# A change to a kernel

A Trainium2 kernel in raw Bass. Each change is traced through the code before it is run; then its result is given, and at the end why.

## The inputs

From the reference program:

~~~python
D_MODEL = 1024
BATCH = 1
SEQ = 128
DEPTH = 1
DEC_BATCH = 1
DEC_SEQ = 1024
PAST_LEN = 256
GRID_W = 64
MIX_WIDTH = D_MODEL
POOL_WIDTH = MIX_WIDTH // 4
POOL_WINDOWS = (2, 4, 8, 16)
N_POOL_GROUPS = len(POOL_WINDOWS)
POOL_GROUP = POOL_WIDTH // N_POOL_GROUPS
NA_WIDTH = MIX_WIDTH // 2
NA_HEAD_DIM = 64
NA_HEADS = NA_WIDTH // NA_HEAD_DIM
NA_ROWS = 8
NA_COLS = 16
Q_BLOCK = 128
DN_WIDTH = MIX_WIDTH - POOL_WIDTH - NA_WIDTH
DN_HEAD_DIM = 64
DN_HEADS = DN_WIDTH // DN_HEAD_DIM
DN_CONV = 4
DN_CHUNK = 64
N_EXPERTS = 16
N_EXPERT_GROUPS = 4
EXPERTS_PER_GROUP = N_EXPERTS // N_EXPERT_GROUPS
TOP_K = 2
D_EXPERT = 512
IN_SIZES = (POOL_WIDTH, NA_WIDTH, NA_WIDTH, NA_WIDTH, 3 * DN_WIDTH, DN_WIDTH, 2 * DN_HEADS, 2 * DN_HEADS)
IN_WIDTH = sum(IN_SIZES)
EPS = 1e-6
F32 = jnp.float32
kernel_name = 'hybrid_pool_natten_deltanet_moe_diffusion_step'
~~~

The reference program's inputs, by name, type and shape:

~~~text
x_prompt: float32 [1, 128, 1024]
x_sample: float32 [1, 1024, 1024]
cache_na_k: float32 [1, 1, 8, 256, 64]
cache_na_v: float32 [1, 1, 8, 256, 64]
state_dn: float32 [1, 1, 2, 4, 64, 64]
c: float32 [1, 1024]
c_ctx: float32 [1024]
norm1_g: float32 [1, 1024]
norm2_g: float32 [1, 1024]
w_ada: float32 [1, 1024, 6144]
b_ada: float32 [1, 6144]
w_in: float32 [1, 1024, 2832]
w_out: float32 [1, 1024, 1024]
w_pool: float32 [1, 4, 64, 64]
pool_scale: float32 [1, 256]
q_norm_g: float32 [1, 64]
k_norm_g: float32 [1, 64]
rpb: float32 [1, 8, 15, 31]
dn_conv_w: float32 [1, 4, 768]
dn_a_log: float32 [1, 2, 4]
dn_dt_bias: float32 [1, 2, 4]
dn_norm_g: float32 [1, 64]
w_router: float32 [1024, 16]
b_router: float32 [16]
w_gate: float32 [1, 16, 1024, 512]
w_up: float32 [1, 16, 1024, 512]
w_down: float32 [1, 16, 512, 1024]
~~~

## The kernel

This version passes the check below. Parts that the changes do not touch are left out, as marked.

~~~python
import concourse.bass as bass
from concourse import mybir
F32 = mybir.dt.float32
U32 = mybir.dt.uint32
F32R = mybir.dt.float32r
ALU = mybir.AluOpType
ACT = mybir.ActivationFunctionType
AX = mybir.AxisListType
P = 128
D = 1024
KD = D // P
CTX, LAT = 128, 1024
N_TOK = CTX + LAT
NT = N_TOK // P
POOL_W, NA_W, DN_W = 256, 512, 256
HEAD = 64
NA_H, DN_H = NA_W // HEAD, DN_W // HEAD
IN_W = POOL_W + 3 * NA_W + 3 * DN_W + DN_W + 4 * DN_H
PAST = 256
N_EXP, GRP, TOP = 16, 4, 2
# ... lines 21 to 26 left out
RPB_ROW = RPB_REP * RPB_W
POOL_PAD = 8
POOL_CTX = POOL_PAD
POOL_LAT = POOL_CTX + CTX + POOL_PAD
POOL_ROW = POOL_LAT + LAT + POOL_PAD
CONV_CTX = 1
CONV_LAT = CONV_CTX + CTX + 2 + 1
CONV_ROW = CONV_LAT + LAT + 2
CAP = 256
UNITS = 6
UNIT_X, UNIT_H = 7, 6
OVER = (2 * N_TOK - 2 * CAP) // P
SLOTS = N_EXP * CAP + OVER * P
COL_POOL = 0
COL_Q = COL_POOL + POOL_W
COL_K = COL_Q + NA_W
COL_V = COL_K + NA_W
COL_DN = COL_V + NA_W
COL_Z = COL_DN + 3 * DN_W
# ... lines 46 to 49 left out
for _name, _n in (("ident", P), ("tri_f", P), ("tri_b", P), ("block", P), ("strict_f", P), ("strict_b", P),
                  ("level_f", 6 * P), ("level_b", 6 * P), ("colmask", GRID), ("before", P), ("ones", P),
                  ("grid16", 16), ("token", NT), ("over_id", OVER)):
# ... lines 53 to 58 stand in the diff
    base = (nc.sbuf_base + 31) // 32 * 32
    arena = nc.alloc_sbuf_tensor("arena", [P, s.WORDS], F32)
    s.arena = arena
    def view(at, *shape):
        n = 1
        for x in shape:
            n *= x
        assert at + n <= s.WORDS, (at, n)
        v = arena[:, at:at + n]
        if len(shape) == 2:
            v = v.rearrange("p (a b) -> p a b", a=shape[0])
# ... lines 70 to 80 stand in the diff
    cst = lambda name, *shape: view(CST[name][0], *(shape or (CST[name][1],)))
    s.ident, s.tri_f, s.tri_b, s.block = cst("ident"), cst("tri_f"), cst("tri_b"), cst("block")
    s.strict_f, s.strict_b = cst("strict_f"), cst("strict_b")
    s.level_f, s.level_b = cst("level_f", 6, P), cst("level_b", 6, P)
    s.colmask, s.before, s.ones = cst("colmask"), cst("before"), cst("ones")
    s.grid16, s.token, s.over_id = cst("grid16"), cst("token"), cst("over_id")
    at = CST_W
    s.mod_a1 = view(at, KD, 2); at += 16
    s.mod_b1 = view(at, KD, 2); at += 16
# ... lines 90 to 100 left out
    s.cond = view(at, KD, 2); at += 16
    assert at <= 3072, at
    B = 3072
# ... lines 104 to 121 stand in the diff
    s.vc_tm = view(48116, 2, NA_W)
    s.kc_tm = view(49140, 2, NA_W)
    s.sq_ring = [view(50164 + 512 * i, 512) for i in range(2)]
# ... lines 125 to 130 left out
    s.bias = [view(21604 + 896 * i, 14, GRID) for i in range(2)]
# ... lines 132 to 135 left out
    s.o_naT = view(3072, 4, N_TOK)
    s.o_dn = view(7680, NT, DN_W)
    s.qkv_tm = view(21604, NT, 3 * DN_W)
    at = 28516
# ... lines 140 to 145 left out
    s.S_lat = view(at, 2, 4, HEAD); at += 512
    s.fin_r = view(at, NT * DN_H); at += 36
    s.dn_gain = view(at, HEAD); at += 64
# ... lines 149 to 155 stand in the diff
    at += 14 * 1024
    s.swT = [view(14656 + 512 * i, 512) for i in range(2)]
    s.sqd = [view(15680 + 512 * i, 512) for i in range(2)]
    s.sqT, s.skT, s.skbT, s.swT, s.sqd = [[v[0:HEAD, :] for v in pair] for pair in (s.sqT, s.skT, s.skbT, s.swT, s.sqd)]
    assert at <= 53120, at
    s.o_poolT = view(14656, 2, N_TOK)
    s.o_dnT = view(16960, 2, N_TOK)
# ... lines 163 to 179 left out
    at = 52000
# ... lines 181 to 186 left out
    at = 27648
# ... lines 188 to 220 left out
def stage_modulation(nc, s, d):
    sem = s.sem
# ... lines 223 to 230 left out
    with nc.Block() as block:
        @block.sync
        def _(sp):
# ... lines 234 to 247 left out
            for t in range(NT):
                src = d["x_prompt"][0] if t == 0 else d["x_sample"][0, (t - 1) * P:t * P, :]
                sp.dma_start(s.x_all[:, t, :], src).then_inc(s.x_in[t], 16)
# ... lines 251 to 254 left out
        def _(act):
            act.wait_ge(loaded, 16 * 11)
            act.wait_ge(eps_set, 1)
            nc.scalar.activation(s.silu, s.cond, ACT.Silu).then_inc(silu_done, 1)
            for t in range(NT):
                act.wait_ge(s.x_in[t], 16)
                nc.scalar.activation(s.junk, s.x_all[:, t, :], ACT.Square, accum_out=s.ss[:, t:t + 1]).then_inc(squared, 1)
                act.wait_ge(squared, t + 1)
            nc.scalar.activation(s.rstd, s.ss, ACT.Sqrt, bias=s.epsc, scale=1.0 / D)
        @block.vector
        def _(dve):
# ... lines 266 to 276 left out
            nc.vector.tensor_copy(s.mod_b1, tr[:, 0])
            for c in range(2):
                nc.vector.scalar_tensor_tensor(s.mod_a1[:, :, c], tr[:, 1, :, c], 1.0, s.gain1, ALU.add, ALU.mult)
        @block.tensor
        def _(pe):
# ... lines 282 to 291 left out
            for v in range(2):
                for k in range(KD):
                    at = (v * KD + k) * 2
# ... lines 295 to 317 stand in the diff
                act.wait_ge(turned, t + 1)
# ... lines 319 to 326 stand in the diff
            dve.wait_ge(rstd_done, 1)
            def scale_rows(t):
                if t >= 3:
                    dve.wait_ge(turned, t - 2)
                nc.vector.tensor_scalar(s.xn_ring[t % 3], s.x_all[:, t, :], s.rstd[:, t:t + 1], None,
# ... lines 332 to 334 left out
            for t in range(NT):
                if t + 2 < NT:
                    scale_rows(t + 2)
                dve.wait_ge(turned, t + 1)
# ... lines 339 to 345 stand in the diff
            for t in range(NT):
                pe.wait_ge(xn_ready, t + 1)
                if t >= 2:
                    pe.wait_ge(act_out, 4 * (t - 1))
                    pe.wait_ge(dve_out, 4 * (t - 1))
                for k in range(KD):
                    tr = nc.tensor.transpose(place(t)[k // 4][:, (k % 4) * P:(k % 4 + 1) * P],
                                             s.xn_ring[t % 3][:, k * P:(k + 1) * P], s.ident)
# ... lines 354 to 443 stand in the diff
                    nc.vector.scalar_tensor_tensor(out, u[:, k:k + NJ], s.taps[:, c, k:k + 1], out, ALU.mult,
                                                   ALU.add).then_inc(conv_chain if k < 3 else conv_done, 1)
        @block.tensor
# ... lines 447 to 463 stand in the diff
    cache_in, gain_in = sem("cache_in"), sem("kgain_row_in")
    squared, summed, std_done, r_done = sem("qk_squared"), sem("qk_summed"), sem("qk_std_done"), sem("qk_r_done")
    scaled, turned, out = sem("qk_scaled"), sem("qk_turned"), sem("qk_out")
# ... lines 467 to 469 left out
    with nc.Block() as block:
        @block.sync
        def _(sp):
            for i in range(2):
                rows = slice(i * P, (i + 1) * P)
                sp.dma_start(s.kc_tm[:, i, :].rearrange("p (h d) -> p h d", h=NA_H),
                             d["cache_na_k"][0, 0, :, rows, :].rearrange("h p d -> p h d")).then_inc(cache_in, 16)
                sp.dma_start(s.vc_tm[:, i, :].rearrange("p (h d) -> p h d", h=NA_H),
                             d["cache_na_v"][0, 0, :, rows, :].rearrange("h p d -> p h d")).then_inc(cache_in, 16)
            sp.dma_start(s.kgain_row, d["k_norm_g"].to_broadcast([P, HEAD])).then_inc(gain_in, 16)
            sp.wait_ge(kn_done, 1)
            sp.dma_start(d["out_k"][0, 0].rearrange("h p d -> p h d"),
                         s.kn_ctx.rearrange("p (h d) -> p h d", h=NA_H)).then_inc(kn_stored, 16)
            sp.wait_ge(kn_stored, 16)
        @block.scalar
        def _(act):
            for j, (t, w) in enumerate(tiles):
# ... lines 487 to 490 left out
            nc.scalar.activation(s.qk_r, s.qk_ss, ACT.Sqrt, bias=s.epsc, scale=1.0 / HEAD).then_inc(std_done, 1)
            for i in range(2):
                act.wait_ge(kc_turned, i + 1)
                nc.scalar.copy(s.kcT[:, :, i * P:(i + 1) * P], s.bank[4 + i].rearrange("p (a b) -> p a b", a=4)).then_inc(kc_out, 1)
            for j, (t, w) in enumerate(tiles):
                act.wait_ge(turned, j + 1)
                dst = (s.qT, s.kT)[w][:, :, t * P:(t + 1) * P]
# ... lines 498 to 518 left out
        def _(pe):
# ... lines 520 to 524 left out
            for j, (t, w) in enumerate(tiles):
# ... lines 526 to 531 left out
def query_tiles():
    out = []
    rows, kh = LAT // GRID, 8
    for i in range(rows // 2):
        first = [min(max(r - kh // 2, 0), rows - kh) for r in (2 * i, 2 * i + 1)]
        n = first[1] + kh - first[0]
        out.append((1 + i, first[0], n, first[0] - 2 * i + 6))
    out.append((0, None, None, None))
    return out
def stage_attention(nc, s, d):
    sem = s.sem
# ... lines 543 to 549 stand in the diff
    U, Q = len(units), len(tiles)
    def local(q):
        return 0 if tiles[q][2] is None else tiles[q][2] * GRID
    def width(q):
        return P if tiles[q][2] is None else local(q) + PAST
    def blocks(q):
        t, r0, n, _ = tiles[q]
        if n is None:
# ... lines 558 to 562 left out
    with nc.Block() as block:
        @block.sync
        def _(sp):
            load_late(sp, s, d, 0)
            for h in range(NA_H):
                if h >= 2:
                    sp.wait_ge(biased, Q * (h - 1))
                    sp.wait_ge(bias_ready, h - 1)
                for a in range(2):
                    src = bass.AP(tensor=d["rpb_rows"].tensor, offset=(h * 15 + 1 - a) * RPB_ROW + 15,
                                  ap=[[RPB_W - 1, GRID], [RPB_ROW, 14], [1, GRID]])
# ... lines 574 to 579 stand in the diff
                nc.gpsimd.tensor_tensor(b, b, s.colmask.unsqueeze(1).to_broadcast([P, 14, GRID]), ALU.add).then_inc(chain, 1)
                pool.wait_ge(chain, 3 * h + 1)
                nc.gpsimd.tensor_copy(m, b[:, 2:11, :]).then_inc(chain, 1)
                pool.wait_ge(chain, 3 * h + 2)
                nc.gpsimd.memset(m[0:GRID, 8, :], NEG)
# ... lines 585 to 590 stand in the diff
                h, q = units[u]
                n = min(len(blocks(q)), 4) * P
                act.wait_ge(turned, u + 1)
                if u >= 2:
                    act.wait_ge(mixed, u - 1)
                nc.scalar.copy(s.wT[u % 2][:, 0:n], s.pair[u % 3][:, 0:n]).then_inc(act_out, 1)
            def weigh(u):
                h, q = units[u]
                act.wait_ge(neg_max, u + 1)
                w = s.weights[u % 2][:, 0:width(q)]
                nc.scalar.activation(w, w, ACT.Exp, bias=s.at_nm[:, u % 4:u % 4 + 1],
                                     accum_out=s.at_sum[:, u % 4:u % 4 + 1]).then_inc(weighted, 1)
            def mixed_out(u):
                h, q = units[u]
                half, t = slice((h % 2) * HEAD, (h % 2 + 1) * HEAD), tiles[q][0]
                act.wait_ge(mixed, u + 1)
                nc.scalar.copy(s.o_naT[half, h // 2, t * P:(t + 1) * P], s.bank[6 + u % 2][half, 0:P]).then_inc(mixed_read, 1)
# ... lines 608 to 615 left out
        def _(dve):
            def turned_out(u):
                h, q = units[u]
# ... lines 619 to 622 left out
                if n > 0:
                    nc.vector.tensor_copy(s.wT[u % 2][:, 512:512 + n], s.pair[u % 3][:, 512:512 + n]).then_inc(dve_out, 1)
                else:
                    dve.sem_inc(dve_out, 1)
            def biased_max(u):
# ... lines 628 to 638 left out
                else:
                    bias = s.bias_mid[h % 2] if n == 9 else s.bias[h % 2][:, m0:m0 + n, :]
                    m1 = s.at_m1[:, u % 4:u % 4 + 1]
                    nc.vector.tensor_tensor_reduce(out=w[:, 0:L], in0=scores(u)[:, 0:L],
                                                   in1=bias.rearrange("p a b -> p (a b)"), scale=1.0, scalar=NEG,
                                                   op0=ALU.add, op1=ALU.max, accum_out=m1).then_inc(part_max, 1)
                    dve.wait_ge(part_max, h * (Q - 1) + q + 1)
# ... lines 646 to 666 left out
        def _(pe):
            def score(u):
                h, q = units[u]
                t, r0, n, _ = tiles[q]
                half, hp = slice((h % 2) * HEAD, (h % 2 + 1) * HEAD), h // 2
                if u >= 3:
                    pe.wait_ge(act_out, u - 2)
                    pe.wait_ge(dve_out, u - 2)
# ... lines 675 to 691 left out
            def mix(u):
                h, q = units[u]
                half = slice((h % 2) * HEAD, (h % 2 + 1) * HEAD)
                pe.wait_ge(act_out, u + 1)
                pe.wait_ge(dve_out, u + 1)
# ... lines 697 to 711 left out
LATE = list(range(ADA_EARLY, 5 * D // 512))
def load_late(sp, s, d, i):
    src = d["w_ada"][0].rearrange("(k p) n -> p k n", p=P)[:, :, LATE[i] * 512:(LATE[i] + 1) * 512]
    sp.dma_start(s.late_ring[i % 3], src).then_inc(s.late_in[i % 3], 16)
def stage_dn_prepare(nc, s, d):
    b_in, rows_stored = [[s.sem(f"{n}{i}") for i in range(2)] for n in ("late_b_in", "late_stored")]
    rows_done, rows_ready = s.sem("late_rows_done"), s.sem("late_rows_ready")
    sem = s.sem
    small_in, chain = sem("dn_small_in"), sem("dn_chain")
    turned, act_out, dve_out = sem("dn_turned"), sem("dn_act_out"), sem("dn_dve_out")
# ... lines 722 to 729 left out
    with nc.Block() as block:
# ... lines 731 to 751 left out
        def _(dve):
            done = [0]
            def link(ins):
                done[0] += 1
                ins.then_inc(chain, 1)
# ... lines 757 to 771 left out
            for t in range(NT):
                dve.wait_ge(turned, t + 1)
                nc.vector.tensor_copy(s.qkv_tm[:, t, 512:768], s.bank[2 * (t % 2) + 1][:, 0:256]).then_inc(dve_out, 1)
# ... lines 775 to 788 left out
            ps = s.bank[4]
            for dd in range(2):
                nc.vector.tensor_copy(s.cum[:, :, dd * 4:dd * 4 + 4], ps[:, dd * 36:dd * 36 + 36].rearrange("p (t h) -> p t h", h=4)).then_inc(ex_in, 1)
            dve.wait_ge(ex_in, 2)
            nc.vector.tensor_tensor(s.g_rest, ps[:, 72:144].rearrange("p (t h) -> p t h", h=G2), s.cum, ALU.subtract).then_inc(ex_in, 1)
# ... lines 794 to 798 left out
        def _(act):
# ... lines 800 to 804 left out
            nc.scalar.activation(s.a_abs, s.a_abs, ACT.Ln, bias=1.0).then_inc(ln_done, 1)
            for t in range(NT):
                act.wait_ge(turned, t + 1)
                nc.scalar.copy(s.qkv_tm[:, t, 0:512], s.bank[2 * (t % 2)]).then_inc(act_out, 1)
                act.wait_ge(act_out, t + 1)
# ... lines 810 to 813 left out
            nc.scalar.activation(s.dn_ss, s.dn_ss, ACT.Sqrt, bias=s.epsc).then_inc(std_done, 1)
# ... lines 815 to 818 left out
        def _(pe):
# ... lines 820 to 827 left out
            for t in range(NT):
                if t >= 2:
                    pe.wait_ge(act_out, t - 1)
                    pe.wait_ge(dve_out, t - 1)
# ... lines 832 to 843 left out
def stage_dn_scan(nc, s, d):
    sem = s.sem
# ... lines 846 to 868 left out
    with nc.Block() as block:
        @block.sync
        def _(sp):
            for r in dirs:
                sp.dma_start(s.S_lat[0:HEAD, r], d["state_dn"][0, 0, r].rearrange("h k v -> k h v")).then_inc(state_in, 16)
            for c in range(2):
                sp.dma_start(s.pool_rc[:, c], d["pool_counts"][:, c]).then_inc(counts_in[c], 16)
            for r in dirs:
                sp.wait_ge(s_ready[r], 2)
                sp.dma_start(d["out_state"][0, 0, r].rearrange("h k v -> k h v"), s.S_ctx[0:HEAD, r]).then_inc(state_out, 16)
            sp.wait_ge(state_out, 32)
        @block.gpsimd
        def _(pool):
            linked = [0]
            def link(ins):
                linked[0] += 1
                ins.then_inc(pool_chain, 1)
                pool.wait_ge(pool_chain, linked[0])
            def windows(pool, c):
                u, A, B, R = s.pool_fm[:, c], s.pool_a, s.pool_b, POOL_ROW
# ... lines 889 to 900 left out
            for n in range(NT):
                for r in dirs:
# ... lines 903 to 907 left out
                    col = lambda x: x[:, t, r * 4:r * 4 + 4].unsqueeze(2).to_broadcast([P, 4, HEAD])
                    nc.gpsimd.tensor_tensor(heads(s.kb[r]), k, col(s.beta), ALU.mult).then_inc(kb_ready[r], 1)
# ... lines 910 to 913 left out
                    nc.gpsimd.tensor_tensor(heads(s.kd[r]), k, col(s.g_rest), ALU.mult).then_inc(kv_ready[r], 1)
# ... lines 915 to 919 left out
        def _(act):
            for n in range(NT):
                for r in dirs:
# ... lines 923 to 926 left out
                    nc.scalar.copy(s.sqT[r], b[0][0:HEAD, :]).then_inc(cast[r], 1)
                    nc.scalar.copy(s.skT[r], b[1][0:HEAD, :]).then_inc(cast[r], 1)
# ... lines 929 to 936 left out
                for r in dirs:
                    act.wait_ge(l_turned[r], n + 1)
                    nc.scalar.copy(s.LT[r], s.bank[4 * r + 1]).then_inc(lt_ready[r], 1)
                for m in range(1, 7):
                    for r in dirs:
                        act.wait_ge(x_turned[r], 6 * n + m)
                        nc.scalar.copy(s.Z[r], s.bank[4 * r + 3]).then_inc(z_ready[r], 1)
                for r in dirs:
# ... lines 945 to 947 left out
                    nc.scalar.copy(s.su[r], b[1][:, 0:4 * HEAD]).then_inc(wu_ready[r], 1)
# ... lines 949 to 1121 left out
def stage_output(nc, s, d):
    sem = s.sem
# ... lines 1124 to 1126 left out
    w_in, g_in, x_in = sem("w_out_in"), sem("g1_in"), [sem(f"xr_in{i}") for i in range(2)]
    product, gated, added = sem("out_product"), sem("out_gated"), sem("out_added")
    rows_in, n2_squared, n2_std, n2_rstd, a_done, h_half, h_ready = [sem("n2_" + n) for n in ("in", "sq", "std", "rstd", "a", "half", "ready")]
    h_stored, zero_set, zeroed = [sem(f"h2_stored{i}") for i in range(2)], sem("zero_set"), sem("slots_zeroed")
# ... lines 1131 to 1137 left out
    with nc.Block() as block:
        @block.sync
        def _(sp):
# ... lines 1141 to 1151 left out
            for t in range(NT):
                if t >= 2:
                    sp.wait_ge(added, t - 1)
                src = d["x_prompt"][0] if t == 0 else d["x_sample"][0, (t - 1) * P:t * P, :]
# ... lines 1156 to 1312 left out
def stage_route(nc, s, d):
    sem = s.sem
# ... lines 1315 to 1317 left out
    R = s.route
# ... lines 1319 to 1337 left out
        def _(act):
            nc.scalar.activation(R["score"], s.bank[7][:, 0:NT * N_EXP], ACT.Sigmoid).then_inc(sig_done, 1)
        @block.gpsimd
        def _(pool):
            pool.wait_ge(slots_ready, 1)
            for t in range(NT):
                for which in (s.slot_hi, s.slot_lo):
                    nc.gpsimd.indirect_dma_start(out=d["slot_token"], out_offset=bass.IndirectOffsetOnAxis(ap=which[:, t:t + 1], axis=0),
                                                 in_=s.token_id[:, t:t + 1], in_offset=None).then_inc(scattered, 16)
            pool.wait_ge(scattered, 16 * 2 * NT)
        @block.tensor
        def _(pe):
            pe.wait_ge(mask_ready, 1)
            nc.tensor.matmul(s.bank[5][:, 0:NT * N_EXP], s.before, R["mask"], start=True, stop=True)
            nc.tensor.matmul(s.bank[6][:, 0:NT * N_EXP], s.ones, R["mask"], start=True, stop=True).then_inc(counted, 1)
            pe.wait_ge(g2_in, 32)
            for i in range(2):
                for k in range(KD):
                    mm = nc.tensor.matmul(s.bank[i][0:2, :], s.silu[:, k, :], s.g2_ring[i][:, k, :], start=(k == 0), stop=(k == KD - 1))
            mm.then_inc(g2_done, 1)
# ... lines 1358 to 1438 left out
def unit_source(d, j):
    e, half = j // UNITS, (j % UNITS) // 2 % 2
    kind = ("w_gate", "w_up", "w_gate", "w_up", "w_down", "w_down")[j % UNITS]
    if kind == "w_down":
        half = j % 2
    src = d[kind][0, e].rearrange("(k p) n -> p k n", p=P)
    k = src.shape[1] // 2
    return src[:, half * k:(half + 1) * k, :]
def load_unit(sp, s, d, j):
    src = unit_source(d, j)
    sp.dma_start(s.unit_x[j % UNIT_X].rearrange("p (k n) -> p k n", n=src.shape[2]), src).then_inc(s.unit_in[j % UNIT_X], 16)
def stage_experts(nc, s, d):
    sem = s.sem
    high_done, low_done, first_half = sem("unit_high"), sem("unit_low"), sem("first_half")
# ... lines 1453 to 1470 left out
    with nc.Block() as block:
        @block.sync
        def _(sp):
            for j in range(UNIT_X, N_UNITS):
                multiplied(sp, j - UNIT_X)
                load_unit(sp, s, d, j)
        @block.gpsimd
        def _(pool):
            for e in range(N_EXP):
                if e >= 1:
                    pool.wait_ge(turned, 2 * e)
                for i in range(2):
                    nc.gpsimd.indirect_dma_start(out=s.hg_rows[:, i, :], out_offset=None, in_=d["h2_rows"],
                                                 in_offset=bass.IndirectOffsetOnAxis(ap=s.slot_idx[:, 2 * e + i:2 * e + i + 1], axis=0)
                                                 ).then_inc(gathered, 16)
        @block.scalar
        def _(act):
            def split(j):
                if j >= N_UNITS:
                    return
                act.wait_ge(s.unit_in[j % UNIT_X], 16 * (j // UNIT_X + 1))
                if j >= UNIT_H:
                    multiplied(act, j - UNIT_H)
                nc.scalar.copy(s.unit_high[j % UNIT_H], s.unit_x[j % UNIT_X]).then_inc(high_done, 1)
# ... lines 1495 to 1500 left out
            def hid_split(u):
                act.wait_ge(hid_done, u + 1)
                nc.scalar.copy(s.hid_high[:, u % FB, :], s.hid_whole[u % 2]).then_inc(hid_high, 1)
# ... lines 1504 to 1506 left out
            for e in range(N_EXP):
                for j in range(2, UNITS):
                    split(UNITS * e + j)
                for f in range(FB):
# ... lines 1511 to 1514 left out
                    nc.scalar.activation(s.sg[u % 2], s.bank[4 + f][:, 0:CAP], ACT.Silu).then_inc(silu_done, 1)
# ... lines 1516 to 1522 left out
                for i in range(2):
# ... lines 1524 to 1527 left out
                    nc.scalar.copy(s.y_rows[v % 3][:, 0:512], s.bank[2 * i]).then_inc(y_act, 1)
                    act.wait_ge(y_act, v + 1)
                    act.wait_ge(y_dve, v + 1)
                    act.dma_start(d["slot_rows"][v * P:(v + 1) * P, :], s.y_rows[v % 3]).then_inc(y_stored[v % 3], 16)
# ... lines 1532 to 1534 left out
        def _(dve):
            def split(j):
                if j >= N_UNITS:
                    return
                dve.wait_ge(high_done, j + 1)
                nc.vector.tensor_tensor(s.unit_low[j % UNIT_X], s.unit_x[j % UNIT_X], s.unit_high[j % UNIT_H].bitcast(F32), ALU.subtract).then_inc(low_done, 1)
            def turned_out(e):
                for i in range(2):
                    for b in range(2):
                        dve.wait_ge(rows_high, 4 * e + 2 * i + b + 1)
                        cols = slice(i * P, (i + 1) * P)
                        nc.vector.tensor_tensor(s.hgT_low[:, 4 * b:4 * b + 4, cols], s.bank[2 * i + b].rearrange("p (a b) -> p a b", a=4),
                                                s.hgT_high[:, 4 * b:4 * b + 4, cols].bitcast(F32), ALU.subtract).then_inc(rows_low, 1)
            def hid_split(u):
                dve.wait_ge(hid_high, u + 1)
                nc.vector.tensor_tensor(s.hid_low[:, u % FB, :], s.hid_whole[u % 2], s.hid_high[:, u % FB, :].bitcast(F32),
                                        ALU.subtract).then_inc(hid_low, 1)
# ... lines 1552 to 1554 left out
            for e in range(N_EXP):
                for j in range(2, UNITS):
                    split(UNITS * e + j)
                for f in range(FB):
# ... lines 1559 to 1562 left out
                    nc.vector.tensor_tensor(s.hid_whole[u % 2], s.sg[u % 2], s.bank[4 + f][:, CAP:2 * CAP], ALU.mult).then_inc(hid_done, 1)
# ... lines 1564 to 1577 left out
        def _(pe):
# ... lines 1579 to 1592 left out
            def gate_up_half(e, h):
                j = UNITS * e + 2 * h
                pe.wait_ge(low_done, j + 2)
# ... lines 1596 to 1606 left out
            def down(e):
                j = UNITS * e + 4
                pe.wait_ge(low_done, j + 2)
# ... lines 1610 to 1636 left out
def stage_further(nc, s, d):
    n_over = nc.values_load(s.over_table[0:1, OVER:OVER + 1], min_val=0, max_val=OVER)
    first = N_EXP * CAP
# ... lines 1640 to 1642 left out
    sem = s.sem
    idx_in, w_in, rows_in, turned, out = sem("fu_idx"), sem("fu_w"), sem("fu_rows"), sem("fu_turned"), sem("fu_out")
    gate_up, silu_done, hid_ready, down, y_ready, stored = [sem("fu_" + n) for n in ("gate_up", "silu", "hid", "down", "y", "stored")]
    counted = [idx_in, w_in, turned, out, gate_up, silu_done, hid_ready, down, y_ready, stored]
    with nc.If(n_over > 0):
        with nc.Fori(0, OVER) as o:
            with nc.Block() as block:
                @block.sync
                def _(sp):
                    with nc.allow_non_contiguous_dma(reason="one token number per slot"):
                        sp.dma_start(s.further_idx, d["slot_token"][bass.ds(first + o * P, P), :]).then_inc(idx_in, 16)
                    e = sp.value_load(s.over_table[0:1, bass.ds(o, 1)], min_val=0, max_val=N_EXP - 1)
                    for j, kind in enumerate(kinds):
                        src = d[kind][0].rearrange("e (k p) n -> p (e k) n", p=P)
                        k = src.shape[1] // N_EXP
                        sp.dma_start(Wv[j], src[:, bass.ds(e * k, k), :]).then_inc(w_in, 16)
                    sp.wait_ge(y_ready, 4)
                    sp.dma_start(d["slot_rows"][bass.ds(first + o * P, P), :], s.y_ring[0]).then_inc(stored, 16)
                    sp.wait_ge(stored, 16)
                @block.gpsimd
                def _(pool):
                    pool.wait_ge(idx_in, 16)
                    nc.gpsimd.indirect_dma_start(out=s.hg[0][:, 0, :], out_offset=None, in_=d["h2_rows"],
                                                 in_offset=bass.IndirectOffsetOnAxis(ap=s.further_idx, axis=0)).then_inc(rows_in, 16)
                    pool.wait_ge(rows_in, o * 16 + 16)
                @block.tensor
                def _(pe):
# ... lines 1670 to 1674 left out
                    pe.wait_ge(w_in, 48)
# ... lines 1676 to 1688 left out
                def _(act):
                    act.wait_ge(turned, 1)
                    for half in range(2):
                        nc.scalar.copy(s.hgT[0][:, 4 * half:4 * half + 4, 0:P], s.bank[half].rearrange("p (a b) -> p a b", a=4)).then_inc(out, 1)
                    for f in range(FB):
                        act.wait_ge(gate_up, f + 1)
                        nc.scalar.activation(s.further_gate[:, f, :], s.bank[2 + f][:, 0:P], ACT.Silu).then_inc(silu_done, 1)
                @block.vector
                def _(dve):
                    for f in range(FB):
                        dve.wait_ge(silu_done, f + 1)
                        nc.vector.tensor_tensor(s.hid[0][:, f, 0:P], s.further_gate[:, f, :], s.bank[2 + f][:, P:2 * P], ALU.mult).then_inc(hid_ready, 1)
                    dve.wait_ge(down, 1)
                    for half in range(2):
                        nc.vector.tensor_copy(s.y_ring[0][:, half * 512:(half + 1) * 512], s.bank[6 + half]).then_inc(y_ready, 2)
# ... lines 1704 to 1707 left out
def stage_combine(nc, s, d):
    sem = s.sem
    g_in, in_hi, in_lo = sem("g2_in"), [sem(f"y_hi{i}") for i in range(3)], [sem(f"y_lo{i}") for i in range(3)]
    weighted, summed, gated, ready, stored = sem("y_weighted"), sem("y_summed"), sem("y_gated"), sem("y_ready"), s.out_sem["y_out"]
    with nc.Block() as block:
        @block.sync
        def _(sp):
            for c in range(2):
                sp.dma_start(s.g2_row[:, c, :], d["mod_rows"][c:c + 1, 5 * D:6 * D].to_broadcast([P, D])).then_inc(g_in, 16)
            for t in range(NT):
                sp.wait_ge(ready, t + 1)
                dst = d["out_y_prompt"][0] if t == 0 else d["out_y_sample"][0, (t - 1) * P:t * P, :]
                sp.dma_start(dst, s.x1[:, t, :]).then_inc(stored, 16)
            sp.wait_ge(stored, 16 * NT)
        @block.gpsimd
        def _(pool):
            for t in range(NT):
                if t >= 3:
                    pool.wait_ge(ready, t - 2)
                for buf, idx, got in ((s.y_hi, s.slot_hi, in_hi), (s.y_lo, s.slot_lo, in_lo)):
                    nc.gpsimd.indirect_dma_start(out=buf[t % 3], out_offset=None, in_=d["slot_rows"],
                                                 in_offset=bass.IndirectOffsetOnAxis(ap=idx[:, t:t + 1], axis=0)).then_inc(got[t % 3], 16)
        @block.scalar
        def _(act):
            for t in range(NT):
                a = s.y_hi[t % 3]
                act.wait_ge(in_hi[t % 3], 16 * (t // 3 + 1))
                nc.scalar.activation(a, a, ACT.Copy, scale=s.w_hi[:, t:t + 1]).then_inc(weighted, 1)
# ... lines 1736 to 1784 left out
        for at, n in ((POOL_CTX, CTX), (POOL_LAT, LAT)):
# ... lines 1786 to 1791 left out
IN_SHAPES = {
    "x_prompt": (1, CTX, D), "x_sample": (1, LAT, D), "cache_na_k": (1, 1, NA_H, PAST, HEAD),
    "cache_na_v": (1, 1, NA_H, PAST, HEAD), "state_dn": (1, 1, 2, DN_H, HEAD, HEAD), "c": (1, D), "c_ctx": (D,),
    "norm1_g": (1, D), "norm2_g": (1, D), "w_ada": (1, D, 6 * D), "b_ada": (1, 6 * D), "w_in": (1, D, IN_W),
    "w_out": (1, D, D), "w_pool": (1, 4, HEAD, HEAD), "pool_scale": (1, POOL_W), "q_norm_g": (1, HEAD),
    "k_norm_g": (1, HEAD), "dn_conv_w": (1, 4, 3 * DN_W), "dn_a_log": (1, 2, DN_H), "dn_dt_bias": (1, 2, DN_H),
# ... lines 1798 to 1800 left out
def declare(nc, inputs):
# ... lines 1802 to 1807 left out
    for name, a in own.items():
        a = np.ascontiguousarray(a)
        arrays[f"in_{name}"] = a
        d[name] = nc.dram_tensor(f"in_{name}", a.shape, F32, kind="ExternalInput").ap()
    outs = [("out_y_prompt", (1, CTX, D)), ("out_y_sample", (1, LAT, D)), ("out_k", (1, 1, NA_H, CTX, HEAD)),
            ("out_v", (1, 1, NA_H, CTX, HEAD)), ("out_state", (1, 1, 2, DN_H, HEAD, HEAD))]
    for name, shape in outs:
        d[name] = nc.dram_tensor(name, shape, F32, kind="ExternalOutput").ap()
    d["rpb_rows"] = nc.dram_tensor("rpb_rows", (NA_H * 15, RPB_ROW), F32).ap()
    d["mod_rows"] = nc.dram_tensor("mod_rows", (2, 6 * D), F32).ap()
    d["h2_rows"] = nc.dram_tensor("h2_rows", (N_TOK, D), F32).ap()
    d["slot_token"] = nc.dram_tensor("slot_token", (SLOTS, 1), U32).ap()
    d["slot_rows"] = nc.dram_tensor("slot_rows", (SLOTS, D), F32).ap()
    s = Store()
# ... lines 1822 to 1833 stand in the diff
    held = []
    def sem(name):
        held.append(nc.alloc_semaphore(name))
        return held[-1]
    s.sem = sem
# ... lines 1839 to 1841 left out
def kernel(**inputs):
# ... lines 1843 to 1845 left out
    arrays, d, outs, s = declare(nc, inputs)
# ... lines 1847 to 1849 left out
    return tuple(r.results[0][name] for name in outs)
~~~

## The check

Each version is built for the chip and then run in the instruction-level simulator with its race detector on. The run must end, and the outputs must be finite and agree with the reference within bounds. A version can fail by a data race, a semaphore race, a deadlock, NaN or inf, wrong values, a read of memory that it has not written, or a refusal by the build. The simulator fills memory that was never written with NaN and refuses most reads of bytes that still belong to an earlier tile.

## Change 1, to the kernel above

~~~diff
--- before.py
+++ after.py
@@ -53,6 +53,26 @@
     CST[_name] = (_at, _n)
     _at += _n
 CST_W = _at
+THIRD = N_TOK // 3
+def tile_of_third(v, t):
+    return v[t // 3][:, :, (t % 3) * P:(t % 3 + 1) * P]
+GROUPS = [(COL_Z, DN_W + 4 * DN_H, "zba", 0, 37880, 40056),
+          (COL_DN, 256, "dn", 0, 30824, 32872),
+          (COL_DN + 256, 256, "dn", 2, 26216, 28264),
+          (COL_DN + 512, 256, "dn", 4, 21608, 23656),
+          (COL_Q, 256, "q", 0, 37880, 39928),
+          (COL_Q + 256, 256, "q", 256, 30824, 32872),
+          (COL_K, 256, "k", 0, 37880, 39928),
+          (COL_K + 256, 256, "k", 256, 30824, 32872),
+          (COL_V, 252, "v", 0, 37880, 39896),
+          (COL_V + 252, 260, "v", 252, 12288, 41912),
+          (COL_POOL, POOL_W, "pool", 0, 37880, 39928)]
+FREE_AFTER = [None, None, None, None, 0, 1, 4, 5, 6, 0, 8]
+HIGH_AFTER = FREE_AFTER[:10] + [9]
+def load_projection(sp, s, d, g):
+    col, width = GROUPS[g][:2]
+    src = d["w_in"][0].rearrange("(k p) n -> p k n", p=P)[:, :, col:col + width]
+    sp.dma_start(s.w_whole[g], src).then_inc(s.w_loaded[g], 16)
 class Store:
     pass
 def views(nc, s):
@@ -70,11 +90,11 @@
         elif len(shape) == 3:
             v = v.rearrange("p (a b c) -> p a b c", a=shape[0], b=shape[1])
         return v
-    def parts(name, at, *shape):
+    def parts(name, at, *shape, dtype=F32R):
         n = 1
         for x in shape:
             n *= x
-        v = nc.alloc_sbuf_tensor_at(name, [P, n], F32R, offset=base + 4 * at)[:, :]
+        v = nc.alloc_sbuf_tensor_at(name, [P, n], dtype, offset=base + 4 * at)[:, :]
         return v.rearrange("p (a b) -> p a b", a=shape[0]) if len(shape) == 2 else v
     s.view = view
     s.cst = view(0, CST_W)
@@ -104,18 +124,24 @@
     s.mod = view(B, 2 * D)
     s.ada_ring = [view(B + 2 * D + i * 4096, KD, 512) for i in range(ADA_EARLY)]
     s.b_ada = view(30820, 2 * D)
-    s.hT = view(B, KD, N_TOK)
+    s.hT_high = [parts(f"hT_high{i}", B + 3072 * i, KD, THIRD) for i in range(3)]
+    s.hT_whole = [parts(f"hT_whole{i}", 43992 + 3072 * i, KD, THIRD, dtype=F32) for i in range(3)]
+    s.hT_low = [parts(f"hT_low{i}", 43992 + 3072 * i, KD, THIRD) for i in range(3)]
     s.pool_fm = view(12288, 2, POOL_ROW)
     s.qkv_fm = view(14656, 6, CONV_ROW)
     s.q_tm = view(21604, NT, NA_W)
     s.k_tm = view(26212, NT, NA_W)
     s.v_tm = view(30820, NT, NA_W)
     s.zba = view(35428, NT, DN_W + 4 * DN_H)
-    s.w_ring = [view(37876 + 4096 * i, KD * 512) for i in range(2)]
+    s.w_whole, s.w_low, s.w_high = [], [], []
+    for g, (_, width, _, _, x_at, high_at) in enumerate(GROUPS):
+        s.w_whole.append(parts(f"w_whole{g}", x_at, KD, width, dtype=F32))
+        s.w_low.append(parts(f"w_low{g}", x_at, KD, width))
+        s.w_high.append(parts(f"w_high{g}", high_at, KD, width))
     s.x_all = view(21604, NT, D)
-    s.xn_ring = [view(46068 + 1024 * i, D) for i in range(3)]
-    s.junk = view(49140, D)
-    s.zero_rows = view(50164, D)
+    s.xn_ring = [view(30820 + 1024 * i, D) for i in range(3)]
+    s.junk = view(33892, D)
+    s.zero_rows = view(28032, D)
     s.qT = view(37876, 4, N_TOK)
     s.kT = view(42484, 4, N_TOK)
     s.kcT = view(47092, 4, PAST)
@@ -149,7 +175,6 @@
     s.kb, s.vb, s.kg, s.kd, s.su, s.vn = [[view(at + 512 * j + 256 * i, 256) for i in range(2)] for j in range(6)]
     at += 6 * 512
     assert at <= 35428, at
-    s.conv = [view(46068 + 1160 * i, CONV_ROW - 3) for i in range(2)]
     at = 37876
     (s.sqT, s.skT, s.skbT, s.pos, s.neg, s.dec, s.decT, s.eb, s.L, s.LT, s.attT, s.X, s.Z,
      s.Y) = [[view(at + 1024 * j + 512 * i, 512) for i in range(2)] for j in range(14)]
@@ -295,23 +320,16 @@
                     tr = nc.tensor.transpose(s.bank[2][:, at:at + 2], s.mod[0:2, v * D + k * P:v * D + (k + 1) * P],
                                              s.ident[0:2, 0:2])
             tr.then_inc(turned, 1)
-GROUPS = [(COL_POOL, POOL_W, "fm"), (COL_DN, 384, "fm"), (COL_DN + 384, 384, "fm"), (COL_Q, 512, "q"),
-          (COL_K, 512, "k"), (COL_V, 512, "v"), (COL_Z, DN_W + 4 * DN_H, "zba")]
-def load_projection(sp, s, d, g):
-    col, width, _ = GROUPS[g]
-    src = d["w_in"][0].rearrange("(k p) n -> p k n", p=P)[:, :, col:col + width]
-    sp.dma_start(s.w_ring[g % 2][:, 0:KD * width].rearrange("p (k n) -> p k n", k=KD), src).then_inc(s.w_loaded[g % 2], 16)
 def stage_norm1(nc, s, d):
     sem = s.sem
-    rstd_done = sem("n1_rstd_done")
+    rstd_done, high_done = sem("n1_rstd_done"), sem("n1_high")
     xn_ready, turned, act_out, dve_out = sem("xn_ready"), sem("xn_turned"), sem("n1_act_out"), sem("n1_dve_out")
     def place(t):
         return [s.bank[2 * (t % 2)], s.bank[2 * (t % 2) + 1]]
     with nc.Block() as block:
         @block.sync
         def _(sp):
-            for g in range(2):
-                load_projection(sp, s, d, g)
+            load_projection(sp, s, d, 0)
         @block.scalar
         def _(act):
             for t in range(NT):
@@ -319,8 +337,17 @@
                 c = 0 if t == 0 else 1
                 for k in range(KD // 2):
                     ps = place(t)[k // 4][:, (k % 4) * P:(k % 4 + 1) * P]
-                    nc.scalar.activation(s.hT[:, k, t * P:(t + 1) * P], ps, ACT.Identity, bias=s.mod_b1[:, k, c:c + 1],
+                    nc.scalar.activation(tile_of_third(s.hT_whole, t)[:, k], ps, ACT.Identity, bias=s.mod_b1[:, k, c:c + 1],
                                          scale=s.mod_a1[:, k, c:c + 1]).then_inc(act_out, 1)
+                act.wait_ge(act_out, 4 * (t + 1))
+                act.wait_ge(dve_out, 4 * (t + 1))
+                nc.scalar.copy(tile_of_third(s.hT_high, t), tile_of_third(s.hT_whole, t)).then_inc(high_done, 1)
+        @block.gpsimd
+        def _(pool):
+            for t in range(NT):
+                pool.wait_ge(high_done, t + 1)
+                nc.gpsimd.tensor_tensor(tile_of_third(s.hT_low, t), tile_of_third(s.hT_whole, t),
+                                        tile_of_third(s.hT_high, t).bitcast(F32), ALU.subtract)
         @block.vector
         def _(dve):
             nc.vector.reciprocal(s.rstd, s.rstd).then_inc(rstd_done, 1)
@@ -339,7 +366,7 @@
                 c = 0 if t == 0 else 1
                 for k in range(KD // 2, KD):
                     ps = place(t)[k // 4][:, (k % 4) * P:(k % 4 + 1) * P]
-                    nc.vector.tensor_scalar(s.hT[:, k, t * P:(t + 1) * P], ps, s.mod_a1[:, k, c:c + 1],
+                    nc.vector.tensor_scalar(tile_of_third(s.hT_whole, t)[:, k], ps, s.mod_a1[:, k, c:c + 1],
                                             s.mod_b1[:, k, c:c + 1], ALU.mult, ALU.add).then_inc(dve_out, 1)
         @block.tensor
         def _(pe):
@@ -354,90 +381,106 @@
                 tr.then_inc(turned, 1)
 def stage_project(nc, s, d):
     sem = s.sem
-    groups, w_loaded = GROUPS, s.w_loaded
     product, act_out, dve_out, padded, v_stored = sem("proj_product"), sem("proj_act_out"), sem("proj_dve_out"), sem("proj_padded"), s.out_sem["v_stored"]
-    rows_zeroed = sem("rows_zeroed")
+    high_done, low_done = sem("w_high"), sem("w_low")
     taps_in, conv_chain, conv_done, conv_silu = sem("taps_in"), sem("conv_chain"), sem("conv_done"), sem("conv_silu")
     NJ = CONV_ROW - 3
     tm_dst = {"q": s.q_tm, "k": s.k_tm, "v": s.v_tm, "zba": s.zba}
     units = []
-    for g, (col, width, kind) in enumerate(groups):
-        mine = []
-        if kind == "fm":
+    for g, (_, width, kind, first, _, _) in enumerate(GROUPS):
+        if kind in ("dn", "pool"):
             for c in range(width // P):
-                if g == 0:
-                    row, ctx_at, lat_at = s.pool_fm[:, c], POOL_CTX, POOL_LAT
-                else:
-                    row, ctx_at, lat_at = s.qkv_fm[:, (g - 1) * 3 + c], CONV_CTX, CONV_LAT
-                mine.append((g, (c * P, P), (0, P), row[:, ctx_at:ctx_at + CTX]))
-                for half in range(2):
-                    mine.append((g, (c * P, P), (P + 512 * half, 512), row[:, lat_at + 512 * half:lat_at + 512 * (half + 1)]))
+                row, ctx_at, lat_at = ((s.pool_fm[:, c], POOL_CTX, POOL_LAT) if kind == "pool" else
+                                       (s.qkv_fm[:, first + c], CONV_CTX, CONV_LAT))
+                for at in range(0, N_TOK, THIRD):
+                    outs = [(0, P, row[:, ctx_at:ctx_at + P]), (P, THIRD, row[:, lat_at:lat_at + THIRD - P])] if at == 0 else \
+                        [(0, THIRD, row[:, lat_at + at - P:lat_at + at - P + THIRD])]
+                    units.append((g, (c * P, P), (at, THIRD), outs))
         else:
-            for t in range(NT):
-                mine.append((g, None, (t * P, P), tm_dst[kind][:, t, :]))
-        units += mine
+            for i in range(NT):
+                units.append((g, None, (i * P, P), [(0, width, tm_dst[kind][:, i, first:first + width])]))
     last_of = {u[0]: i for i, u in enumerate(units)}
-    widths = [w for _, w, _ in groups]
+    LAST_DN, LAST_V = last_of[3], last_of[9]
+    def split_after(g):
+        if HIGH_AFTER[g] == g - 1:
+            return last_of[g - 1] - 1 - (last_of[g - 1] - 1) % 2
+        return (last_of[g - 1] + last_of[g - 2] if g > 1 else last_of[0]) // 4 * 2
     def conv_row(i):
-        first = last_of[2] + 3 - last_of[2] % 2
+        first = LAST_DN + 3 - LAST_DN % 2
         c = (i - first) // 6
         return c if i >= first and (i - first) % 6 == 0 and c < 6 else None
     def out_of(i):
         g, wc, (t0, n), _ = units[i]
-        return s.bank[i % 4][:, 0:(n if wc else widths[g])]
-    def w_view(g):
-        return s.w_ring[g % 2][:, 0:KD * widths[g]].rearrange("p (k n) -> p k n", k=KD)
+        return s.bank[i % 4][:, 0:(n if wc else GROUPS[g][1])]
     with nc.Block() as block:
         @block.sync
         def _(sp):
             with nc.allow_non_contiguous_dma(reason="conv taps onto partitions"):
                 for k in range(4):
                     sp.dma_start(s.taps[:, :, k], d["dn_conv_w"][0, k].rearrange("(c p) -> p c", p=P)).then_inc(taps_in, 16)
-            for g in range(2, len(groups)):
-                sp.wait_ge(product, last_of[g - 2] + 1)
+            for g in range(1, len(GROUPS)):
+                if FREE_AFTER[g] is not None:
+                    sp.wait_ge(product, last_of[FREE_AFTER[g]] + 1)
                 load_projection(sp, s, d, g)
-            last_v = last_of[5]
-            sp.wait_ge(act_out, last_v // 2 + 1)
-            sp.wait_ge(dve_out, last_v // 2 + 1)
+            sp.wait_ge(act_out, LAST_V // 2 + 1)
+            sp.wait_ge(dve_out, (LAST_V + 1) // 2)
             sp.dma_start(d["out_v"][0, 0].rearrange("h p d -> p h d"),
                          s.v_tm[:, 0, :].rearrange("p (h d) -> p h d", h=NA_H)).then_inc(v_stored, 16)
             sp.wait_ge(v_stored, 16)
         @block.gpsimd
         def _(pool):
+            for at, n in ((0, 1), (CONV_CTX + CTX, 3), (CONV_LAT + LAT, 2)):
+                nc.gpsimd.memset(s.qkv_fm[:, :, at:at + n], 0.0).then_inc(padded, 1)
+            pool.wait_ge(product, LAST_V + 1)
             for at, n in ((0, POOL_PAD), (POOL_CTX + CTX, POOL_PAD), (POOL_LAT + LAT, POOL_PAD)):
                 nc.gpsimd.memset(s.pool_fm[:, :, at:at + n], 0.0)
-            for at, n in ((0, 1), (CONV_CTX + CTX, 3), (CONV_LAT + LAT, 2)):
-                nc.gpsimd.memset(s.qkv_fm[:, :, at:at + n], 0.0).then_inc(padded, 1)
-            nc.gpsimd.memset(s.zero_rows, 0.0).then_inc(padded, 1)
-            pool.wait_ge(padded, 4)
-            for i in range(OVER):
-                pool.dma_start(d["slot_rows"][(N_EXP * CAP) + i * P:(N_EXP * CAP) + (i + 1) * P, :], s.zero_rows).then_inc(rows_zeroed, 16)
-            pool.wait_ge(rows_zeroed, 16 * OVER)
         @block.scalar
         def _(act):
+            def split(g):
+                act.wait_ge(s.w_loaded[g], 16)
+                if HIGH_AFTER[g] is not None:
+                    act.wait_ge(product, last_of[HIGH_AFTER[g]] + 1)
+                nc.scalar.copy(s.w_high[g], s.w_whole[g]).then_inc(high_done, 1)
+            split(0)
+            split(1)
             for i in range(0, len(units), 2):
                 act.wait_ge(product, i + 1)
-                nc.scalar.copy(units[i][3], out_of(i)).then_inc(act_out, 1)
+                for a, b, dst in units[i][3]:
+                    ins = nc.scalar.copy(dst, out_of(i)[:, a:b])
+                ins.then_inc(act_out, 1)
+                for g in range(2, len(GROUPS)):
+                    if split_after(g) == i:
+                        split(g)
                 if conv_row(i - 1) is not None:
                     c = conv_row(i - 1)
                     act.wait_ge(conv_done, c + 1)
-                    nc.scalar.activation(s.qkv_fm[:, c, 0:NJ], s.conv[c % 2], ACT.Silu).then_inc(conv_silu, 1)
+                    nc.scalar.activation(s.qkv_fm[:, c, 0:NJ], s.conv, ACT.Silu).then_inc(conv_silu, 1)
         @block.vector
         def _(dve):
+            def split(g):
+                dve.wait_ge(high_done, g + 1)
+                nc.vector.tensor_tensor(s.w_low[g], s.w_whole[g], s.w_high[g].bitcast(F32), ALU.subtract).then_inc(low_done, 1)
+            split(0)
+            split(1)
             for i in range(1, len(units), 2):
                 dve.wait_ge(product, i + 1)
-                nc.vector.tensor_copy(units[i][3], out_of(i)).then_inc(dve_out, 1)
+                for a, b, dst in units[i][3]:
+                    ins = nc.vector.tensor_copy(dst, out_of(i)[:, a:b])
+                ins.then_inc(dve_out, 1)
+                for g in range(2, len(GROUPS)):
+                    if split_after(g) + 1 == i:
+                        split(g)
                 c = conv_row(i)
                 if c is None:
                     continue
                 if c == 0:
                     dve.wait_ge(taps_in, 64)
                     dve.wait_ge(padded, 3)
-                    dve.wait_ge(act_out, last_of[2] // 2 + 1)
-                    dve.wait_ge(dve_out, (last_of[2] + 1) // 2)
-                if c >= 2:
-                    dve.wait_ge(conv_silu, c - 1)
-                u, out = s.qkv_fm[:, c], s.conv[c % 2]
+                    dve.wait_ge(act_out, LAST_DN // 2 + 1)
+                    dve.wait_ge(dve_out, (LAST_DN + 1) // 2)
+                if c >= 1:
+                    dve.wait_ge(conv_silu, c)
+                u, out = s.qkv_fm[:, c], s.conv
                 nc.vector.tensor_scalar(out, u[:, 0:NJ], s.taps[:, c, 0:1], None, ALU.mult).then_inc(conv_chain, 1)
                 for k in range(1, 4):
                     dve.wait_ge(conv_chain, 3 * c + k)
@@ -447,17 +490,17 @@
         def _(pe):
             for i, (g, wc, (t0, n), _) in enumerate(units):
                 if i == 0 or units[i - 1][0] != g:
-                    pe.wait_ge(w_loaded[g % 2], 16 * (g // 2 + 1))
+                    pe.wait_ge(low_done, g + 1)
                 if i >= 4:
                     pe.wait_ge(act_out if i % 2 == 0 else dve_out, (i - 4) // 2 + 1)
-                w = w_view(g)
+                w, h = (s.w_high[g], s.w_low[g]), (s.hT_high, s.hT_low)
                 for k in range(KD):
-                    if wc:
-                        mm = nc.tensor.matmul(out_of(i), w[:, k, wc[0]:wc[0] + wc[1]], s.hT[:, k, t0:t0 + n],
-                                              start=(k == 0), stop=(k == KD - 1))
-                    else:
-                        mm = nc.tensor.matmul(out_of(i), s.hT[:, k, t0:t0 + n], w[:, k, :],
-                                              start=(k == 0), stop=(k == KD - 1))
+                    for n_pass, (a, b) in enumerate(((0, 0), (0, 1), (1, 0))):
+                        first, last = (k, n_pass) == (0, 0), (k, n_pass) == (KD - 1, 2)
+                        if wc:
+                            mm = nc.tensor.matmul(out_of(i), w[a][:, k, wc[0]:wc[0] + wc[1]], h[b][t0 // THIRD][:, k, :], start=first, stop=last)
+                        else:
+                            mm = nc.tensor.matmul(out_of(i), tile_of_third(h[a], t0 // P)[:, k], w[b][:, k, :], start=first, stop=last)
                 mm.then_inc(product, 1)
 def stage_heads(nc, s, d):
     sem = s.sem
@@ -543,7 +586,7 @@
     bias_in, bias_ready = [sem(f"bias_in{i}") for i in range(2)], sem("bias_ready")
     scored, biased, neg_max, weighted = sem("at_scored"), sem("at_biased"), sem("at_neg_max"), sem("at_weighted")
     turned, act_out, dve_out = sem("at_turned"), sem("at_act_out"), sem("at_dve_out")
-    part_max = sem("at_part_max")
+    part_max, zero_set, rows_zeroed = sem("at_part_max"), sem("zero_rows_set"), sem("rows_zeroed")
     inverse, normed, mixed, mixed_read, chain = [sem("at_" + n) for n in ("inverse", "normed", "mixed", "mixed_read", "chain")]
     tiles = query_tiles()
     units = [(h, q) for h in range(NA_H) for q in range(len(tiles))]
@@ -574,6 +617,7 @@
                     sp.dma_start(s.bias[h % 2][a * GRID:(a + 1) * GRID], src).then_inc(bias_in[h % 2], 16)
         @block.gpsimd
         def _(pool):
+            nc.gpsimd.memset(s.zero_rows, 0.0).then_inc(zero_set, 1)
             for h in range(NA_H):
                 b, m = s.bias[h % 2], s.bias_mid[h % 2]
                 pool.wait_ge(bias_in[h % 2], 32 * (h // 2 + 1))
@@ -585,6 +629,10 @@
                 nc.gpsimd.memset(m[GRID:P, 0, :], NEG).then_inc(chain, 1)
                 pool.wait_ge(chain, 3 * h + 3)
                 nc.gpsimd.nop().then_inc(bias_ready, 1)
+            pool.wait_ge(zero_set, 1)
+            for i in range(OVER):
+                pool.dma_start(d["slot_rows"][(N_EXP * CAP) + i * P:(N_EXP * CAP) + (i + 1) * P, :], s.zero_rows).then_inc(rows_zeroed, 16)
+            pool.wait_ge(rows_zeroed, 16 * OVER)
         @block.scalar
         def _(act):
             def turned_out(u):
@@ -1822,12 +1870,13 @@
     s.out_sem = {name: nc.alloc_semaphore(name) for name in ("v_stored", "kn_stored", "state_out", "y_out")}
     s.x_in = [nc.alloc_semaphore(f"x_in{i}") for i in range(NT)]
     s.late_in = [nc.alloc_semaphore(f"late_in{i}") for i in range(3)]
-    s.w_loaded = [nc.alloc_semaphore(f"w_in_loaded{i}") for i in range(2)]
+    s.w_loaded = [nc.alloc_semaphore(f"w_in_loaded{i}") for i in range(len(GROUPS))]
     s.unit_in = [nc.alloc_semaphore(f"unit_in{i}") for i in range(UNIT_X)]
-    s.WORDS = 53120
+    s.WORDS = 53208
     views(nc, s)
     psum = nc.alloc_psum_tensor("psum", [P, 8 * 512], F32)
     s.bank = [psum[:, 512 * i:512 * (i + 1)] for i in range(8)]
+    s.conv = psum[:, 2048:2048 + CONV_ROW - 3]
     s.pair = [psum[:, 1024 * i:1024 * (i + 1)] for i in range(4)]
     return arrays, d, [n for n, _ in outs], s
 def run_stage(nc, s, d, stage):
~~~

### Trace

1. Hunks in order.
- GROUPS becomes eleven groups with load and high addresses; FREE_AFTER, HIGH_AFTER and load_projection follow.
- parts takes a dtype. hT becomes high/whole/low thirds and w_ring becomes w_whole/w_low/w_high. xn_ring, junk and zero_rows move.
- s.conv leaves SBUF for PSUM.
- stage_norm1 loads only group 0, splits hT on ScalarE and subtracts on GpSimd.
- stage_project gets new units, splits, waits and a three-pass matmul.
- Attention takes over the zeroing of slot_rows.
- w_loaded grows to 11 semaphores and WORDS to 53208.

2. SBUF space. 53208 words are 212832 bytes, 352 more than before. The Trainium skill gives about 208 KiB usable on trn2, 212992 bytes, so 160 bytes remain for `base`, whose value is not printed. hT_low ends at 43992 + 3*3072 = 53208, exactly WORDS. The 252/260 cut of V saves 32 words against 256/256. All new `parts` offsets are multiples of 8 words, thus 32 bytes. Nothing printed exceeds the limit, though the margin is thin.

3. Norm1 addresses. x_all is 21604..30820, xn_ring 30820..33892, junk 33892..34916. Group 0's load is 37880..40056, hT_high 3072..12288, hT_whole 43992..53208. None overlap. In modulation, junk misses b_ada (30820..32868) and x_all. The ada_ring length depends on an unseen constant, but its base did not change.

4. Norm1 order. For tile t, ScalarE and VectorE each add 4 to act_out and dve_out. ScalarE then waits for `4 * (t + 1)` on both, copies to hT_high and increments high_done. GpSimd waits `t + 1` and subtracts in place. Can this stall? At t=2 PE needs act_out 4 and dve_out 4, both given by t=0 before the copy; at t=8 it needs 28, given by t=6. VectorE waits on nothing from the copy. The GpSimd result has no increment; its readers are in the next stage. The passing modulation stage likewise hands rstd over at its Block end without an increment, so the Block boundary orders it. GpSimd touches only SBUF, with same-shape [128,8,128] operands. The in-place write follows ScalarE's read through high_done.

5. Unit numbers. Groups 0 to 10 end at 8, 14, 20, 26, 35, 44, 53, 62, 71, 80, 86. split_after for groups 2..10 gives 10, 16, 22, 30, 38, 48, 56, 66, 78. All are even and rising, each inside the preceding group, so high_done and low_done count groups in order. VectorE splits at the following odd unit, which exists in every case.

6. Could the late split 10 deadlock? ScalarE at i=78 copies, then waits product 81, unit 80. Unit 80 needs act_out (80-4)//2+1 = 39, reached with unit 76. Unit 79 needs dve_out 38, reached with unit 75. So unit 80 finishes without the blocked ScalarE. VectorE splits at 79 after high_done 11, and unit 81 follows low_done 11. Loads: group 10 waits product 72, group 8 waits 54 before its split at 56. All precede their users.

7. Weight overlaps.
- Group 4 (37880..41976) covers group 0, and both load and split wait on group 0's last product.
- Groups 5 and 7 follow 1 and 5; 6 and 8 follow 4 and 6.
- Group 9's high part is 41912..43992, yet `HIGH_AFTER[9]` is 0, while group 6's high part ends at 41976. Is there a race over those 64 words? Split 9 runs at i=66 after `act.wait_ge(product, i + 1)`, 67, past group 6's end of 54. That closes it.
- Group 10's high part 39928..41976 meets groups 8 and 9; it waits product 81.

8. Outputs over weights. q_tm (21604..26212) covers group 3, but group 4's first copy waits product 28. k_tm covers group 2 and is written from unit 45; v_tm covers groups 1, 5, 7 and is written from unit 63. pool_fm (12288..14640) covers group 9's whole and low; its copies start at unit 81, and the pad memset waits `LAST_V + 1`, product 81. All pass.

9. Output pieces. For dn at=0, columns 0..128 go to context and 128..384 to latent 0..256; at=384 gives 256..640, at=768 gives 640..1024. Full cover. Only the last copy increments. Does PE overwrite a bank before the first copy is read? ScalarE and VectorE queues are strict FIFO in the Trainium skill, and PE waits for the second copy. The out_v waits are act_out 41 and dve_out 40: even units 0..80 are 41 and odd units 1..79 are 40. Correct.

10. Conv in PSUM. NJ = 1155 fp32, columns 2048..3203, banks 4 to 6; products use banks 0 to 3. VectorE's in-place accumulate has one PSUM tensor input, which the skill's PSUM page allows, and writes fp32. Rows fall at i = 29, 35, .. 59. Row c waits conv_silu c, so ScalarE has left the buffer; ScalarE waits conv_done c+1. Increments of conv_chain are three per row, matching `3 * c + k`. At i=29 VectorE needs act_out 14 and dve_out 13, both reached by unit 26. At i=30 ScalarE runs split 5 first, needing only product 15 and its load, then the Silu. No cycle appears.

11. Matmul. Sizes 384, 272, 256, 252 and 260 stay under 512. Start is on (k, pass) = (0, 0) and stop on (7, 2), one group per bank. high*high, high*low and low*high keep all but the tiny low*low product. PE waits low_done g+1, which follows high_done, so both parts are written under their own names.

12. Zeroing. zero_rows 28032..29056 lies in k_tm, consumed in stage_heads, and below v_tm at 30820. The attention views near 28032 are left out. The memset increments zero_set, waited before the 14 DMAs, and all 224 counts are awaited before expert rows are stored.

13. Weighing. No printed access lacks an order, a writer or a legal operand. The riskiest new access is group 9's high write, closed by product 67 at i=66. What remains is the unseen `base`, hidden views near 28032, and F32R output from GpSimd, on which the Trainium skill does not say. The forecast is a pass.

Verdict before the run: it passes the check (chance of passing: 80 in 100).

### Result

The version passed the check.

## Why change 1 passed

A near version read memory that it had not written, or went out of bounds:

~~~text
RuntimeError: Attempt to read data for sbuf tensor arena (id: 6) accessed memory that's potentially conflicting with
  - w_low9_86 (line 97, 
~~~

From that version to this one:

~~~diff
--- before.py
+++ after.py
@@ -430,8 +430,9 @@
         @block.gpsimd
         def _(pool):
+            for at, n in ((0, 1), (CONV_CTX + CTX, 3), (CONV_LAT + LAT, 2)):
+                nc.gpsimd.memset(s.qkv_fm[:, :, at:at + n], 0.0).then_inc(padded, 1)
+            pool.wait_ge(product, LAST_V + 1)
             for at, n in ((0, POOL_PAD), (POOL_CTX + CTX, POOL_PAD), (POOL_LAT + LAT, POOL_PAD)):
                 nc.gpsimd.memset(s.pool_fm[:, :, at:at + n], 0.0)
-            for at, n in ((0, 1), (CONV_CTX + CTX, 3), (CONV_LAT + LAT, 2)):
-                nc.gpsimd.memset(s.qkv_fm[:, :, at:at + n], 0.0).then_inc(padded, 1)
         @block.scalar
         def _(act):
~~~

The weak point is `s.pool_fm`, whose bytes now hold group 9's weights first. In the code, `POOL_ROW` is 1176, so `view(12288, 2, POOL_ROW)` spans 12288..14640. `w_whole9` and `w_low9` span 12288..14368 (8 * 260 words). Five of the six eight-word pads lie inside them; only the last, at 14632, does not.

This version clears the pads after `pool.wait_ge(product, LAST_V + 1)`. `LAST_V` is 80, so product 81 means that the last V matmul has finished with `w_low9`. The pool copies start at unit 81 and fill only the columns between pads.

The near version cleared the pads at the start of the block with no such wait. Group 9's load and subtraction came later and replaced the zeros. The message then names a read through `arena` that conflicts with `w_low9_86`; the reader is likely `windows`, which takes `s.pool_fm[:, c]`, though the message does not name it. The qkv pads keep their early memset, since no weight group lies in 14656..21604.

In the passing kernel before the change, the early memset was safe: `hT` ended at 12288 and `w_ring` began at 37876. The deciding rule comes from the code and message: a zero must be written after the last use that the tensor sharing its bytes has before the zero is read.

The trace in hindsight. The forecast was right. Step 8 decided it: it placed group 9's whole and low parts under `pool_fm` and closed the pads with product 81. It did not mention the pads' later reader.

Step 7 is false in "Group 4 (37880..41976) covers group 0": group 0's high part runs 40056..42232, 256 words further. Group 9's high part therefore also meets group 0, over 41912..42232; group 0 ends at unit 8, long before product 67.

Step 12 and the last step lean on left-out views near 28032, and step 2 on an unprinted `base`. The result settles the build's space, the F32R output from GpSimd and those views for this simulator run; a chip was not run.

To carry over. When a change lays temporary weights over a buffer whose padding is cleared once, check that the clearing waits for the last use of those weights, not only that the data copies do.
